# A change to a kernel

A Trainium2 kernel in raw Bass. Each change is traced through the code before it is run; then its result is given, and at the end why.

## The inputs

From the reference program:

~~~python
D_MODEL = 1024
BATCH = 1
SEQ = 128
DEPTH = 2
DEC_BATCH = 1
DEC_SEQ = 128
PAST_LEN = 128
GRID_W = 64
NA_HEADS = 8
NA_HEAD_DIM = 64
NA_WIDTH = NA_HEADS * NA_HEAD_DIM
NA_WIN_ROWS_MAX = 8
NA_WIN_COLS = 16
NA_QBLOCK_COLS = NA_WIN_COLS
NA_KBAND_COLS = 2 * NA_WIN_COLS
ROPE_BASE = 10000.0
CTX_QBLOCK = 128
SSM_HEADS = 8
SSM_HEAD_DIM = 64
SSM_INNER = SSM_HEADS * SSM_HEAD_DIM
SSM_GROUPS = 2
SSM_STATE = 64
SSM_CONV = 3
SSM_CONV_DIM = SSM_INNER + 2 * SSM_GROUPS * SSM_STATE
SSM_CHUNK = 128
GMLP_GROUPS = 4
GMLP_WIDTH = 512
GMLP_CHUNK = 128
GMLP_GROUP_DIM = GMLP_WIDTH // GMLP_GROUPS
N_BRANCHES = 3
MOE_GROUPS = 4
MOE_EXPERTS_PER_GROUP = 8
MOE_EXPERTS = MOE_GROUPS * MOE_EXPERTS_PER_GROUP
MOE_TOP_K = 2
MOE_D_FF = 256
DEEPNORM_ALPHA = (2 * DEPTH) ** 0.25
DEEPNORM_BETA = (8 * DEPTH) ** -0.25
LN_EPS = 1e-5
RMS_EPS = 1e-5
OFF_Q = 0
OFF_K = OFF_Q + NA_WIDTH
OFF_V = OFF_K + NA_WIDTH
OFF_Z = OFF_V + NA_WIDTH
OFF_XBC = OFF_Z + SSM_INNER
~~~

The reference program's inputs, by name, type and shape:

~~~text
x_prompt: float32 [1, 128, 1024]
x_sample: float32 [1, 128, 1024]
cache_k: float32 [1, 2, 8, 128, 64]
cache_v: float32 [1, 2, 8, 128, 64]
state_ssm: float32 [1, 2, 2, 8, 64, 64]
c: float32 [1, 1024]
c_ctx: float32 [1024]
w_ada: float32 [2, 1024, 6144]
b_ada: float32 [2, 6144]
w_in: float32 [2, 1024, 6928]
na_rpb: float32 [2, 8, 15, 31]
ssm_conv_w: float32 [2, 3, 768]
ssm_conv_b: float32 [2, 768]
ssm_a_log: float32 [2, 2, 8]
ssm_dt_bias: float32 [2, 2, 8]
ssm_d: float32 [2, 8]
ssm_norm_g: float32 [2, 512]
gmlp_ln_g: float32 [2, 512]
gmlp_ln_b: float32 [2, 512]
gmlp_ws: float32 [2, 4, 128, 128]
gmlp_bs: float32 [2, 4, 128]
w_branch: float32 [2, 3, 512, 1024]
w_o: float32 [2, 1024, 1024]
ln_g: float32 [2, 2, 1024]
ln_b: float32 [2, 2, 1024]
moe_w_coarse: float32 [2, 1024, 4]
moe_w_fine: float32 [2, 1024, 32]
moe_w1: float32 [2, 32, 1024, 256]
moe_w3: float32 [2, 32, 1024, 256]
moe_w2: float32 [2, 32, 256, 1024]
~~~

## The kernel

This version passes the check below. Parts that the changes do not touch are left out, as marked.

~~~python
from contextlib import ExitStack
import numpy as np
import concourse.bass as bass
from concourse import mybir
F32 = mybir.dt.float32
F32R = mybir.dt.float32r
BF16 = mybir.dt.bfloat16
I32 = mybir.dt.int32
ALU = mybir.AluOpType
ACT = mybir.ActivationFunctionType
X = mybir.AxisListType.X
P = 128
D = 1024
DC = D // P
L = 2
# ... lines 16 to 27 left out
E = 32
EG, EPG = 4, 8
# ... lines 30 to 33 left out
SLOTS = 4
PIECE = 2048
# ... lines 36 to 38 left out
def ada(l, pair, first=0, end=DC):
# ... lines 40 to 57 left out
SPLIT = [p for p in PIECES[0] if p[0] not in RAW_KINDS]
ORDER = (0, 2, 1)
PARTS = 3
NE = EG * EPG
BODY = [("up", 0, 0), ("up", 0, 1)]
for _e in range(1, NE):
    BODY += [("up", _e, 0), ("up", _e, 1), ("down", _e - 1)]
BODY += [("down", NE - 1)]
for _p in PIECES:
# ... lines 67 to 73 stand in the diff
    return sum(incs(pieces[i]) for i in range(k % SLOTS, k + 1, SLOTS))
LOAD_A = [[slot_count(p, k) for k in range(len(p))] for p in PIECES]
LOAD_B = [slot_count(BODY, k) for k in range(len(BODY))]
FULL_A = [a[-SLOTS:] for a in LOAD_A]
FULL_B = LOAD_B[-SLOTS:]
RAW_AT = [[p.index(key) for key in SPLIT] for p in PIECES]
WIDTH = [{"tail": 4 * TAIL, "router": DC * 36}.get(p[0], PIECE) for p in SPLIT]
class Loop:
    def __init__(self, a, b):
        self.a, self.b = a, b
        self.base = [sum(a[:l]) + l * ROUNDS * b for l in range(L + 1)]
    def mixer(self, l, n):
        return self.base[l] + n
    def moe(self, l, rnd, n):
        return self.base[l] + self.a[l] + rnd * self.b + n
N_LOAD = [Loop([FULL_A[l][i] for l in range(L)], FULL_B[i]) for i in range(SLOTS)]
N_SLOT = Loop([len(p) // SLOTS for p in PIECES], len(BODY) // SLOTS)
N_PART = Loop([len(SPLIT) // PARTS] * L, len(BODY) // PARTS)
N_E = Loop([0] * L, NE)
N_G = Loop([0] * L, EG)
ADA_BANK = 4
def make_plan(l):
# ... lines 96 to 124 left out
    def gates(b):
# ... lines 126 to 200 left out
for _plan in PLAN:
# ... lines 202 to 205 left out
    USE.append(_use)
    assert all(u[0] == USE[0][n][0] for n, u in _use.items())
    USES.append(_n)
SUM_BANK, UP_BANK, TURN_BANK = 4, 6, 7
PREP = 5
GATHER = [(UP_BANK, 0), (TURN_BANK, 0), (UP_BANK, 1), (TURN_BANK, 1), (SUM_BANK, 0)]
def prepared_at(i):
    g, e = i // EPG, i % EPG
    return (g + 1, e - 1) if g + 1 < EG and 1 <= e <= PREP else None
def turn_order():
    order = [("gather", 0, 1), ("gather", 0, 3)]
    for i in range(NE):
        if prepared_at(i):
            order.append(("gather",) + prepared_at(i))
        order.append(("hidden", i))
    return order
# ... lines 222 to 227 stand in the diff
def const_array():
    r = np.arange(P)
    out = {"ident": np.eye(P)}
    k, i = r[:, None], r[None, :]
    out["upto"] = k <= i
    out["since"] = k >= i
    out["after"] = k > i
    out["before"] = k < i
    qc, kc = r[:, None] % GRID_W, r[None, :] % GRID_W
# ... lines 237 to 248 left out
    out["iota"] = np.tile(np.arange(128.0), (P, 1))
# ... lines 250 to 259 left out
def hybrid_backbone(nc, A, O):
    with ExitStack() as ctx:
        def sb(name, shape):
            return ctx.enter_context(nc.sbuf_tensor(name, shape, F32))
        def sem(name):
            return ctx.enter_context(nc.semaphore(name))
        bank = [ctx.enter_context(nc.psum_tensor(f"bank{i}", [P, 512], F32)) for i in range(8)]
        raw = sb("raw", [P, SLOTS, PIECE])
        wh = [ctx.enter_context(nc.sbuf_tensor(f"wh{i}", [P, PIECE], F32R)) for i in range(PARTS)]
# ... lines 269 to 296 left out
        rtr = sb("rtr", [P, 2, 48])
        gates = sb("gates", [P, 2, E])
        rank = sb("rank", [P, 16])
        place = sb("place", [P, 2, 2])
        gsel = sb("gsel", [P, 2, EPG])
        gg = sb("gg", [P, 2, EPG])
        need = ctx.enter_context(nc.sbuf_tensor("need", [1, 1], I32))
# ... lines 304 to 337 left out
        qT, kT, cTk, S, pT, yTh, yTl, W, eb, ctS, cbm, lnrow = region(
            "turned", 14,
            ("qT", [HD, 4, P], F32, 0), ("kT", [HD, 4, P], F32, 2), ("cTk", [HD, 4, P], F32, 4),
            ("S", [P, 4, 2 * P], F32, 6),
            ("pT", [P, 2, 4, P], F32, 10),
            ("yTh", [P, BC, 2 * P], F32R, 0), ("yTl", [P, BC, 2 * P], F32R, 4),
# ... lines 344 to 347 left out
        xgh, xgl, selT = (xgh0, xgh1), (xgl0, xgl1), (selT0, selT1)
# ... lines 349 to 359 left out
        C, at = {}, 0
# ... lines 361 to 363 left out
        slot_full = [sem(f"slot_full{i}") for i in range(SLOTS)]
        slot_free = [sem(f"slot_free{i}") for i in range(SLOTS)]
        part_high = [sem(f"part_high{i}") for i in range(PARTS)]
        part_low = [sem(f"part_low{i}") for i in range(PARTS)]
        part_free = [sem(f"part_free{i}") for i in range(PARTS)]
        full = [sem(f"full{i}") for i in range(8)]
        free = [sem(f"free{i}") for i in range(8)]
# ... lines 371 to 432 left out
        need_ready = sem("need_ready")
        sel_ready = sem("sel_ready")
# ... lines 435 to 439 left out
        hidT_high = sem("hidT_high")
# ... lines 441 to 444 left out
        pe_waited = sem("pe_waited")
        pool_waited = sem("pool_waited")
        sp_waited = sem("sp_waited")
        act_waited = sem("act_waited")
        dve_waited = sem("dve_waited")
# ... lines 450 to 452 left out
        def bank_full(eng, l, name):
            b, n = USE[l][name]
            eng.wait_ge(full[b], N_BANK[b].mixer(l, n + 1))
            return bank[b]
        def bank_free(eng, l, name):
            b, n = USE[l][name]
            eng.wait_ge(free[b], N_BANK[b].mixer(l, n + 1))
            return bank[b]
        def fills(ins, name):
            ins.then_inc(full[USE[0][name][0]], 1)
        def frees(ins, name):
            ins.then_inc(free[USE[0][name][0]], 1)
        def loop_uses(b, l, rnd, n):
            return N_BANK[b].moe(l, rnd, n + 1)
        class Tally:
            def __init__(self, eng, rest=None, skipped=None):
                self.eng, self.sems, self.counts = eng, [], []
                self.rest, self.skipped = rest, skipped
            def of(self, sem):
                return sum(n for s, n in zip(self.sems, self.counts) if s is sem)
            def amount(self, sem, n):
                self.sems.append(sem)
                self.counts.append(n)
                if self.rest is not None and self.of(sem) == self.rest.of(sem):
                    return n + self.skipped.of(sem)
# ... lines 478 to 506 stand in the diff
                kind = piece[0]
                if kind == "ada":
                    at, pair, c = piece[1:]
                    w = lay(A["w_ada"], at).rearrange("(p c) n -> p c n", c=DC)
                    return w[:, c:c + 1, pair * PIECE:(pair + 1) * PIECE]
                if kind == "ws":
                    return lay(A["gmlp_ws"], l).rearrange("g i j -> i g j")
                w = lay(A["w_in"], l).rearrange("(p c) n -> p c n", c=DC)
                if kind in OFF and kind != "gate":
                    n = TAIL if kind == "tail" else 512
                    return w[:, 4 * piece[1]:4 * piece[1] + 4, OFF[kind]:OFF[kind] + n]
                if kind == "gate":
                    o = OFF["gate"] + piece[1] * D + piece[2] * 512
                    return w[:, 4 * piece[3]:4 * piece[3] + 4, o:o + 512]
                if kind == "branch":
                    n = piece[2]
                    return lay(A["w_branch"], l)[piece[1]].rearrange("(p c) n -> p c n", c=BC)[:, :, n * 512:(n + 1) * 512]
                if kind == "wo":
                    w = lay(A["w_o"], l).rearrange("(p c) n -> p c n", c=DC)
                    return w[:, 2 * piece[1]:2 * piece[1] + 2, :]
                return lay(A["router"], l).rearrange("(p c) n -> p c n", c=DC)
            sp.dma_start(cs[:, 0, :], A["c_ctx"].rearrange("(p c) -> p c", c=DC)).then_inc(cond_in, 16)
            sp.dma_start(cs[:, 1, :], A["c"][0].rearrange("(p c) -> p c", c=DC)).then_inc(cond_in, 16)
            def load(l, i):
                src = source(l, PIECES[l][i])
                n = src.shape[1] * src.shape[2]
                dst = raw[:, i % SLOTS, 0:n].rearrange("p (c n) -> p c n", n=src.shape[2])
                sp.wait_ge(slot_free[i % SLOTS], N_SLOT.mixer(l, i // SLOTS + 1))
                sp.dma_start(dst, src).then_inc(slot_full[i % SLOTS], 16)
            def expert_loads(l, rnd, first, end):
                for i in range(first, end):
                    kind, e, *h = BODY[i]
                    s = i % SLOTS
                    sp.wait_ge(slot_free[s], N_SLOT.moe(l, rnd, i // SLOTS + 1))
                    if kind == "up":
                        for n, w in enumerate(("moe_w1", "moe_w3")):
                            src = A[w][l, e].rearrange("(p c) f -> p (c f)", c=DC)
                            sp.dma_start(raw[:, s, n * 1024:(n + 1) * 1024],
                                         src[:, h[0] * 1024:(h[0] + 1) * 1024]).then_inc(slot_full[s], 16)
                    else:
                        sp.dma_start(raw[:, s, :], A["moe_w2"][l, e].rearrange("(p c) n -> p (c n)", c=2)).then_inc(slot_full[s], 16)
            for i in range(SLOTS):
                load(0, i)
            sp.dma_start(cst[:, :], A["consts"]).then_inc(once, 16)
            sp.dma_start(x[:, 0, :], A["x_prompt"][0]).then_inc(once, 16)
            sp.dma_start(x[:, 1, :], A["x_sample"][0]).then_inc(once, 16)
# ... lines 553 to 570 stand in the diff
                        if l < L - 1:
                            load(l + 1, i)
            sp.wait_ge(x_ready, 4 * L + 1)
            sp.dma_start(O["y_prompt"][0], x[:, 0, :]).then_inc(out_stored, 16)
            sp.wait_ge(x_ready, 4 * L + 2)
            sp.dma_start(O["y_sample"][0], x[:, 1, :]).then_inc(out_stored, 16)
            sp.wait_ge(out_stored, 32)
        N_PARAM = 10
        @block.gpsimd
        def _(pool):
            pool.sem_inc(stores_done, 1)
# ... lines 582 to 592 left out
            for l in range(L):
                pool.wait_ge(ln_used, 2 * l + 1)
                pool.sem_inc(pool_waited, 1)
# ... lines 596 to 606 left out
                pool.sem_inc(pool_waited, 1)
# ... lines 608 to 610 left out
                pool.sem_inc(pool_waited, 1)
# ... lines 612 to 614 left out
                pool.sem_inc(kv_stored, 1)
                def lay_gain(k):
                    pool.wait_ge(mod_ready, PAIRS * l + k + 2)
                    pool.sem_inc(pool_waited, 1)
# ... lines 619 to 624 left out
                pool.sem_inc(pool_waited, 1)
# ... lines 626 to 628 left out
                pool.sem_inc(pool_waited, 1)
                load_gain(0, gate)
                pool.wait_ge(merge_done, 3 * l + 3)
                pool.sem_inc(pool_waited, 1)
# ... lines 633 to 636 left out
                pool.sem_inc(pool_waited, 1)
                pool.dma_start(lnrow[:, :, :], lay(A["ln_rows"], l)[1].partition_broadcast(P)).then_inc(lnload, 16)
                pool.wait_ge(stored, l * 48 + 48)
                pool.sem_inc(stores_done, 1)
# ... lines 641 to 644 left out
        def _(pe):
            ident = C["ident"]
            owed = []
            def behind(ins):
                if owed:
                    ins.then_inc(*owed.pop())
# ... lines 651 to 656 left out
            def raw_piece(l, key):
                i = PIECES[l].index(key)
                pe.wait_ge(slot_full[i % SLOTS], N_LOAD[i % SLOTS].mixer(l, LOAD_A[l][i]))
# ... lines 660 to 681 left out
            def parts(l, key, width):
                i = SPLIT.index(key)
                pe.wait_ge(part_low[i % PARTS], N_PART.mixer(l, i // PARTS + 1))
# ... lines 685 to 694 left out
            def turn4(l, name, chunks, rows=P, width=P):
                b = bank_free(pe, l, name)
                if rows != P or width != P:
                    pe.sem_inc(pe_waited, 1)
# ... lines 699 to 760 left out
            for s in part_free:
                pe.sem_inc(s, 1)
# ... lines 763 to 766 left out
            for l in range(L):
                def turn_small():
# ... lines 769 to 773 left out
                    pe.sem_inc(pe_waited, 1)
# ... lines 775 to 865 left out
                for n in range(9):
# ... lines 867 to 876 left out
                    if n >= 1:
# ... lines 878 to 892 left out
                        if j == 3:
                            fills(ins, f"y{s}")
                            owed.append((y_sem, 1))
# ... lines 896 to 965 left out
                for s in range(2):
                    mm(t[:, 8:12], C["upto"], one[s], start=s == 0, stop=False)
                    ins = mm(t[:, 8:12], C["after"], one[s], start=False, stop=s == 1)
                fills(ins, "rank")
# ... lines 970 to 973 left out
                def loop_free(rnd, b, n):
                    pe.wait_ge(free[b], loop_uses(b, l, rnd, n))
                def gather(tally, rnd, g, j):
                    if j == 0:
                        pe.wait_ge(sel_ready, N_G.moe(l, rnd, g + 1))
                    b, n = gather_use(g, j)
                    loop_free(rnd, b, n)
                    if j < 4:
                        src, h = ((x2h, 0), (x2h, 1), (x2l, 0), (x2l, 1))[j]
                        for i in range(4):
                            for s in range(2):
                                a = src[:, s, (4 * h + i) * P:(4 * h + i + 1) * P]
                                ins = mm(bank[b][:, i * P:(i + 1) * P], a, selg[:, s, :], start=s == 0, stop=s == 1)
                    else:
                        for s in range(2):
                            turn(bank[b][:, s * P:(s + 1) * P], selg[:, s, :].bitcast(F32), ident)
# ... lines 990 to 996 stand in the diff
                        return [w[i % PARTS] for w in (wh, wl)]
                    def hand_back(key):
                        freed = part_free[BODY.index(key) % PARTS]
                        owed.append((freed, tally.amount(freed, 1)))
                    def up(i):
                        g, e = i // EPG, i % EPG
                        if e == 0:
                            pe.wait_ge(xg_act, N_G.moe(l, rnd, g) * 2 + 2)
                            pe.wait_ge(xg_dve, N_G.moe(l, rnd, g) * 2 + 2)
                        loop_free(rnd, UP_BANK, 2 + i)
                        o = bank[UP_BANK][:, :].rearrange("p (w f) -> p w f", w=2)
                        for h in range(2):
                            w = [p[:, :].rearrange("p (w c f) -> p c w f", w=2, c=4) for p in body_parts(("up", i, h))]
                            for c in range(4):
                                ins = mm3(o, [p[:, 4 * h + c, :] for p in (xgh[g % 2], xgl[g % 2])], [p[:, c] for p in w],
                                          h == 0 and c == 0, h == 1 and c == 3)
                            if h == 0:
                                hand_back(("up", i, 0))
                                if prepared_at(i):
                                    gather(tally, rnd, *prepared_at(i))
                        tally(ins, full[UP_BANK])
                        hand_back(("up", i, 1))
                    def turn_hidden(i):
                        loop_free(rnd, TURN_BANK, TURN_USE["hidden", i])
                        pe.wait_ge(hid_ready, N_E.moe(l, rnd, i + 1))
# ... lines 1022 to 1024 left out
                        tally(ins, full[TURN_BANK])
                    def down(i):
                        g, e = i // EPG, i % EPG
                        w = [p[:, :].rearrange("p (c n) -> p c n", c=2) for p in body_parts(("down", i))]
                        pe.wait_ge(hidT_low, N_E.moe(l, rnd, i + 1))
                        for n in range(2):
                            if e == 0:
                                loop_free(rnd, SUM_BANK + n, g + 1 - n)
                            for c in range(2):
                                ins = mm3(bank[SUM_BANK + n][:, :], [p[:, c, :] for p in (hTTh, hTTl)],
                                          [p[:, c, n * 512:(n + 1) * 512] for p in w], e == 0 and c == 0, e == EPG - 1 and c == 1)
                            if e == EPG - 1:
                                tally(ins, full[SUM_BANK + n])
                        hand_back(("down", i))
                    def scatter(g, last):
                        pe.wait_ge(selT_ready, N_G.moe(l, rnd, g + 1))
                        for n in range(2):
                            pe.wait_ge(yg_low, N_G.moe(l, rnd, g) * 2 + n + 1)
                            for s in range(2):
                                for yg in (ygh, ygl):
                                    ins = mm(bank[2 * s + n][:, :], selT[g % 2][:, s, :], yg[:, n * 512:(n + 1) * 512], start=False,
# ... lines 1046 to 1065 stand in the diff
            act.wait_ge(cond_in, 32)
            A_(tmp[:, 0:16].rearrange("p (s c) -> p s c", s=2), cs[:, :, :], ACT.Silu).then_inc(c_exp, 1)
            def take_row(l, pair, name):
                t = bank_full(act, l, name)
                at, k = (l + 1, 0) if name == "ada_next" else (l, pair)
                if PAIRS * at + k:
                    act.wait_ge(ada_turned, PAIRS * at + k)
                frees(A_(ada_row[:, :], t[:, :], ACT.Copy), name)
                act.drain().then_inc(ada_rows, 1)
            take_row(0, 0, "ada0")
            cut = [0] * L
            def convert_to(l, i):
                while cut[l] <= i:
                    j = cut[l]
                    r, c = RAW_AT[l][j] % SLOTS, j % PARTS
                    n = min(PIECE, WIDTH[j])
                    act.wait_ge(slot_full[r], N_LOAD[r].mixer(l, LOAD_A[l][RAW_AT[l][j]]))
                    act.wait_ge(part_free[c], N_PART.mixer(l, j // PARTS + 1))
                    A_(wh[c][:, 0:n], raw[:, r, 0:n], ACT.Copy).then_inc(part_high[c], 1)
                    cut[l] += 1
            for l in range(L):
# ... lines 1087 to 1089 left out
                def modulate(sec, which, n):
# ... lines 1091 to 1102 left out
                    for s in range(2):
                        if s:
                            act.wait_ge(hT_full, 2 * l + n + 1)
                        A_(hTh[:, :, s * P:(s + 1) * P], merged[:, s, :].rearrange("p (c t) -> p c t", c=DC),
                           ACT.Copy).then_inc(hT_high, 1)
# ... lines 1108 to 1113 left out
                def square_root(n):
                    act.wait_ge(var_ready, 4 * l + n + 1)
                    A_(root[:, :], root[:, :], ACT.Sqrt).then_inc(root_done, 1)
# ... lines 1117 to 1136 left out
                def branch_turned(b):
                    if b:
                        bank_full(act, l, f"br{ORDER[ORDER.index(b) - 1]}11")
                    for s in range(2):
                        t = bank_full(act, l, f"yT{b}{s}")
                        A_(yTh[:, :, s * P:(s + 1) * P], t[:, :].rearrange("p (c t) -> p c t", c=BC),
                           ACT.Copy).then_inc(turned_high, 1)
                def filled(n):
# ... lines 1145 to 1147 left out
                    if n in (3, 5):
                        for m in ((0, 1) if n == 3 else (2,)):
                            act.wait_ge(conv_done, 3 * l + m + 1)
                            A_(xbc[:, 2 * m:2 * m + 2, :], xbc[:, 2 * m:2 * m + 2, :], ACT.Silu).then_inc(xbc_ready, 1)
                    if n == 6:
# ... lines 1153 to 1156 left out
                        A_(dtx[:, 3], dtx[:, 2], ACT.Ln, bias=1.0).then_inc(dt_ln, 1)
# ... lines 1158 to 1190 left out
                A_(acs[:, 0, 16:32], acs[:, 0, 16:32], ACT.Exp).then_inc(rem_exp, 1)
# ... lines 1192 to 1221 left out
                for s in range(2):
                    for h in range(2):
                        t = bank_full(act, l, f"mT{s}{h}")
                        A_(hTh[:, 4 * h:4 * h + 4, s * P:(s + 1) * P], t[:, :].rearrange("p (c t) -> p c t", c=4),
                           ACT.Copy).then_inc(turned_high, 1)
# ... lines 1227 to 1230 left out
                    take_row(l, 0, "ada_next")
                for n in range(2):
                    act.wait_ge(rt_in, 2 * l + n + 1)
                    w = rtr[:, :, 0:4] if n == 0 else rtr[:, :, 40:41]
                    A_(w, w, ACT.Exp).then_inc(rt_exp, 1)
                    if n == 0:
                        for s in range(2):
                            for h in range(2):
                                name = f"x2h{s}{h}"
# ... lines 1240 to 1252 stand in the diff
                            act.wait_ge(full[b], loop_uses(b, l, rnd, g + 1 - n))
                            tally(A_(ygh[:, n * 512:(n + 1) * 512], bank[b][:, :], ACT.Copy), yg_high)
# ... lines 1255 to 1269 stand in the diff
                        tally(A_(sil[:, :], bank[UP_BANK][:, 0:FF], ACT.Silu), sil_done)
                        piece(3 * i + 3)
                        act.wait_ge(full[TURN_BANK], loop_uses(TURN_BANK, l, rnd, TURN_USE["hidden", i]))
                        tally(A_(hTTh[:, :, :], bank[TURN_BANK][:, 0:FF].rearrange("p (c t) -> p c t", c=2), ACT.Copy), hidT_high)
                        if i and e == 0:
                            summed(g - 1)
                        piece(3 * i + 4)
                        piece(3 * i + 5)
                        if i + 1 < NE and prepared_at(i + 1):
# ... lines 1279 to 1296 stand in the diff
        @block.vector
        def _(dve):
            V = nc.vector
            drain = dve.drain
            def tt(o, a, b, op):
                return V.tensor_tensor(o, a, b, op)
            for s in free + slot_free:
                dve.sem_inc(s, 1)
            dve.sem_inc(ln_used, 1)
# ... lines 1306 to 1310 left out
            dve.sem_inc(x_ready, 2)
            def inverse_root(l, n, var):
                V.tensor_scalar(root[:, :], var, EPS, None, ALU.add)
# ... lines 1314 to 1348 left out
            cut = [0] * L
            def convert_to(l, i):
                while cut[l] <= i:
                    j = cut[l]
                    r, c = RAW_AT[l][j] % SLOTS, j % PARTS
                    n = min(PIECE, WIDTH[j])
                    dve.wait_ge(part_high[c], N_PART.mixer(l, j // PARTS + 1))
                    low = wh[c][:, n:2 * n] if SPLIT[j][0] == "router" else wl[c][:, 0:n]
                    tt(low, raw[:, r, 0:n], wh[c][:, 0:n].bitcast(F32), ALU.subtract).then_inc(part_low[c], 1)
                    drain().then_inc(slot_free[r], 1)
                    cut[l] += 1
            for l in range(L):
# ... lines 1361 to 1592 left out
                for n in range(9):
                    if n < 8:
# ... lines 1595 to 1606 left out
                        if n >= 4:
                            gp = slice((j // 2) * HD, (j // 2 + 1) * HD)
                            dve.wait_ge(y_sem, 8 * l + n - 1)
                            tt(ctS[gp, n % 2], eb[gp], bc(xbc[gp, 5, P:2 * P], 1, 4), ALU.mult).then_inc(ct_done, 1)
# ... lines 1611 to 1664 left out
                dve.sem_inc(ln_used, 1)
# ... lines 1666 to 1674 left out
                def r_(a, b):
                    return rtr[:, :, a:b]
# ... lines 1677 to 1681 left out
                def first(a, n, rev, m):
                    tt(r_(a, a + n), r_(a, a + n), bc(C[rev], 1, 2), ALU.mult)
                    drain()
                    V.tensor_reduce(r_(m, m + 1), r_(a, a + n), X, ALU.max)
                    drain()
                    tt(r_(a, a + n), r_(a, a + n), r_(m, m + 1).to_broadcast([P, 2, n]), ALU.is_equal)
                    drain()
                first(8, 4, "rev4", 5)
                dve.sem_inc(onehot_ready, 1)
                for s in range(2):
                    tt(tmp[:, 512 + 32 * s:544 + 32 * s].rearrange("p (e g) -> p e g", g=4),
                       lg[:, s, 4:36].rearrange("p (g e) -> p e g", g=4), bc(rtr[:, s, 8:12], 1, 8), ALU.mult)
                drain()
                V.tensor_reduce(r_(16, 24), tmp[:, 512:576].rearrange("p (s e g) -> p s e g", s=2, g=4), X, ALU.add)
                drain()
                V.tensor_reduce(r_(6, 7), r_(16, 24), X, ALU.max)
                drain()
                tt(r_(24, 32), r_(16, 24), r_(6, 7).to_broadcast([P, 2, 8]), ALU.is_equal)
                drain()
                first(24, 8, "rev8", 5)
                V.scalar_tensor_tensor(out=r_(16, 24), in0=r_(24, 32), scalar=-BIG, in1=r_(16, 24), op0=ALU.mult, op1=ALU.add)
                drain()
                V.tensor_reduce(r_(7, 8), r_(16, 24), X, ALU.max)
                drain()
# ... lines 1706 to 1711 stand in the diff
                V.tensor_scalar(r_(42, 43), r_(40, 41), 1.0, None, ALU.add)
                drain()
                tt(r_(43, 44), r_(41, 42), r_(42, 43), ALU.mult)
                drain()
                V.reciprocal(r_(44, 45), r_(43, 44))
                drain()
                tt(r_(45, 46), r_(44, 45), r_(40, 41), ALU.mult)
                drain()
                tt(r_(24, 32), r_(24, 32), r_(44, 45).to_broadcast([P, 2, 8]), ALU.mult)
                tt(r_(32, 40), r_(32, 40), r_(45, 46).to_broadcast([P, 2, 8]), ALU.mult)
                drain()
                tt(r_(24, 32), r_(24, 32), r_(32, 40), ALU.add)
                drain()
# ... lines 1725 to 1754 stand in the diff
                        if j < 4:
                            h = j - 2
                            tally(V.tensor_copy(xgl[g % 2][:, 4 * h:4 * h + 4, :], bank[b][:, :].rearrange("p (c t) -> p c t", c=4)), free[b])
                            tally(drain(), xg_dve)
                        else:
                            V.tensor_copy(gg[:, g % 2, :], bank[b][:, 256:256 + EPG])
                            tally(V.tensor_copy(selT[g % 2][:, :, :], bank[b][:, 0:256].rearrange("p (s t) -> p s t", s=2)), free[b])
                            tally(drain(), selT_ready)
                    def summed(g):
                        for n in range(2):
                            b = SUM_BANK + n
                            dve.wait_ge(full[b], loop_uses(b, l, rnd, g + 1 - n))
                            dve.wait_ge(yg_high, N_G.moe(l, rnd, g) * 2 + (n + 1))
# ... lines 1768 to 1781 stand in the diff
                        tally(V.scalar_tensor_tensor(out=hid[:, :], in0=bank[UP_BANK][:, FF:2 * FF], scalar=gg[:, g % 2, e:e + 1],
                                                     in1=sil[:, :], op0=ALU.mult, op1=ALU.mult), free[UP_BANK])
                        tally(drain(), hid_ready)
                        piece(3 * i + 3)
                        dve.wait_ge(full[TURN_BANK], loop_uses(TURN_BANK, l, rnd, TURN_USE["hidden", i]))
                        dve.wait_ge(hidT_high, N_E.moe(l, rnd, i + 1))
                        tally(tt(hTTl[:, :, :], bank[TURN_BANK][:, 0:FF].rearrange("p (c t) -> p c t", c=2),
                                 hTTh[:, :, :].bitcast(F32), ALU.subtract), free[TURN_BANK])
                        tally(drain(), hidT_low)
# ... lines 1791 to 1813 stand in the diff
                dve.sem_inc(ln_used, 1)
_SHAPES = dict(y_prompt=(1, P, D), y_sample=(1, P, D), new_k=(1, L, HEADS, P, HD), new_v=(1, L, HEADS, P, HD),
               new_state=(1, L, 2, HEADS, HD, HD))
def kernel(**inputs):
    import numpy as _np
    import concourse.bacc as _bacc
    from concourse import mybir as _mybir
    from concourse.bass_utils import run_bass_kernel_spmd as _run
    a = {n: _np.ascontiguousarray(w) for n, w in inputs.items()}
    a["router"] = _np.concatenate([a.pop("moe_w_coarse"), a.pop("moe_w_fine")], 2)
    a["chan_rows"] = _np.concatenate([a.pop("ssm_conv_w").reshape(L, 18, P), a.pop("ssm_conv_b").reshape(L, 6, P), a.pop("gmlp_bs")], 1)
    a["head_rows"] = _np.concatenate([a.pop("ssm_dt_bias").reshape(L, 16), a.pop("ssm_a_log").reshape(L, 16), a.pop("ssm_d")], 1)
    a["rows3"] = _np.stack([a.pop("gmlp_ln_g"), a.pop("gmlp_ln_b"), a.pop("ssm_norm_g")], 1)
    a["ln_rows"] = _np.stack([a.pop("ln_g"), a.pop("ln_b")], 2)
# ... lines 1828 to 1838 left out
~~~

## The check

Each version is built for the chip and then run in the instruction-level simulator with its race detector on. The run must end, and the outputs must be finite and agree with the reference within bounds. A version can fail by a data race, a semaphore race, a deadlock, NaN or inf, wrong values, a read of memory that it has not written, or a refusal by the build. The simulator fills memory that was never written with NaN and refuses most reads of bytes that still belong to an earlier tile.

## Change 1, to the kernel above

~~~diff
--- before.py
+++ after.py
@@ -67,7 +67,6 @@
     assert len(_p) % SLOTS == 0 and [p for p in _p if p[0] not in RAW_KINDS] == SPLIT
 assert len(BODY) % SLOTS == 0 and len(SPLIT) % PARTS == 0 and len(BODY) % PARTS == 0
 ROUNDS = 2
-HEAD = NE - 4
 def incs(piece):
     return 32 if piece[0] == "up" else 16
 def slot_count(pieces, k):
@@ -222,6 +221,7 @@
 TURN_USE = {key: n for n, key in enumerate(turn_order())}
 def gather_use(g, j):
     return GATHER[j] if g == 0 else (TURN_BANK, TURN_USE["gather", g, j])
+ACT_FREES = [(b, sum(gather_use(g, j)[0] == b for g in range(EG) for j in range(2))) for b in (UP_BANK, TURN_BANK)]
 LOOP_USES = [0, 0, 0, 0, 1 + EG, EG, 2 + NE, len(TURN_USE)]
 N_BANK = [Loop([u[i] for u in USES], LOOP_USES[i]) for i in range(8)]
 CONST = dict(ident=128, upto=128, since=128, after=128, before=128, window=128, cos=64, sin=64, rev4=4, rev8=8, iota=128, pick=8)
@@ -478,29 +478,20 @@
                 return n
             def __call__(self, ins, sem, n=1):
                 ins.then_inc(sem, self.amount(sem, n))
-            def skip_others(self):
-                left = []
-                for s in self.skipped.sems:
-                    if not self.rest.of(s) and not any(s is t for t in left):
-                        left.append(s)
-                if left:
-                    self.eng.drain()
-                for s in left:
-                    self.eng.sem_inc(s, self.skipped.of(s))
-        def rounds(eng, waited, l, stream):
-            eng.sem_inc(waited, 1)
-            stream(Tally(eng), 0, 0, HEAD, False)
+        def rounds(eng, waited, l, begin, stream, freed=()):
+            begin(Tally(eng), 0)
             eng.wait_ge(need_ready, l + 1)
             eng.sem_inc(waited, 1)
             more = eng.value_load(need[0:1, 0:1], min_val=0, max_val=1)
             rest, skipped = Tally(eng), Tally(eng)
             with eng.If(more > 0):
-                stream(rest, 0, HEAD, NE, False)
-                stream(skipped, 1, 0, NE, True)
+                stream(rest, 0, False)
+                begin(skipped, 1)
+                stream(skipped, 1, True)
+            for b, n in freed:
+                skipped.amount(free[b], n)
             with eng.Else():
-                closing = Tally(eng, rest, skipped)
-                closing.skip_others()
-                stream(closing, 0, HEAD, NE, True)
+                stream(Tally(eng, rest, skipped), 0, True)
         @block.sync
         def _(sp):
             def source(l, piece):
@@ -553,18 +544,17 @@
             for l in range(L):
                 for i in range(SLOTS, len(PIECES[l])):
                     load(l, i)
-                sp.sem_inc(sp_waited, 1)
-                expert_loads(l, 0, 0, 3 * HEAD)
+                expert_loads(l, 0, 0, SLOTS)
                 sp.wait_ge(need_ready, l + 1)
                 sp.sem_inc(sp_waited, 1)
                 more = sp.value_load(need[0:1, 0:1], min_val=0, max_val=1)
                 with sp.If(more > 0):
-                    expert_loads(l, 0, 3 * HEAD, len(BODY))
+                    expert_loads(l, 0, SLOTS, len(BODY))
                     expert_loads(l, 1, 0, len(BODY))
                     for i in range(SLOTS if l < L - 1 else 0):
                         load(l + 1, i)
                 with sp.Else():
-                    expert_loads(l, 0, 3 * HEAD, len(BODY))
+                    expert_loads(l, 0, SLOTS, len(BODY))
                     for i in range(SLOTS):
                         sp.wait_ge(slot_free[i], N_SLOT.moe(l, 1, 1))
                         sp.sem_inc(slot_full[i], FULL_B[i])
@@ -990,7 +980,7 @@
                         for s in range(2):
                             ins = mm(bank[b][:, 256:256 + EPG], selg[:, s, :].bitcast(F32), gsel[:, s, :], start=s == 0, stop=s == 1)
                     tally(ins, full[b])
-                def stream(tally, rnd, first, end, final):
+                def stream(tally, rnd, final):
                     def body_parts(key):
                         i = BODY.index(key)
                         pe.wait_ge(part_low[i % PARTS], N_PART.moe(l, rnd, i // PARTS + 1))
@@ -1046,20 +1036,21 @@
                                              stop=last and yg is ygl, skip_group_check=True)
                                 if last:
                                     fills(ins, f"moe{s}{n}")
-                    if first == 0:
-                        for j in range(PREP):
-                            gather(tally, rnd, 0, j)
-                    for i in range(first, end):
+                    for j in range(PREP):
+                        gather(tally, rnd, 0, j)
+                    for i in range(NE):
                         up(i)
                         if i:
                             if i % EPG == 1 and i > 1:
                                 scatter(i // EPG - 1, False)
                             down(i - 1)
                         turn_hidden(i)
-                    if end == NE:
-                        down(NE - 1)
-                        scatter(EG - 1, final)
-                rounds(pe, pe_waited, l, stream)
+                    down(NE - 1)
+                    scatter(EG - 1, final)
+                def begin(tally, rnd):
+                    if owed:
+                        pe.drain().then_inc(*owed.pop())
+                rounds(pe, pe_waited, l, begin, stream)
         @block.scalar
         def _(act):
             A_ = nc.scalar.activation
@@ -1240,13 +1231,17 @@
                                 t = bank_full(act, l, name)
                                 frees(A_(x2h[:, s, h * 512:(h + 1) * 512], t[:, :], ACT.Copy), name)
                                 act.drain().then_inc(x2_ready, 1)
-                def stream(tally, rnd, first, end, final):
+                def begin(tally, rnd):
+                    convert(tally, rnd, 0)
+                def convert(tally, rnd, j):
+                    r, c = j % SLOTS, j % PARTS
+                    act.wait_ge(slot_full[r], N_LOAD[r].moe(l, rnd, LOAD_B[j]))
+                    act.wait_ge(part_free[c], N_PART.moe(l, rnd, j // PARTS + 1))
+                    tally(A_(wh[c][:, :], raw[:, r, :], ACT.Copy), part_high[c])
+                def stream(tally, rnd, final):
                     def piece(j):
                         if j < len(BODY):
-                            r, c = j % SLOTS, j % PARTS
-                            act.wait_ge(slot_full[r], N_LOAD[r].moe(l, rnd, LOAD_B[j]))
-                            act.wait_ge(part_free[c], N_PART.moe(l, rnd, j // PARTS + 1))
-                            tally(A_(wh[c][:, :], raw[:, r, :], ACT.Copy), part_high[c])
+                            convert(tally, rnd, j)
                     def summed(g):
                         for n in range(2):
                             b = SUM_BANK + n
@@ -1255,15 +1250,13 @@
                     def gathered(g, j):
                         b, n = gather_use(g, j)
                         act.wait_ge(full[b], loop_uses(b, l, rnd, n))
-                        tally(A_(xgh[g % 2][:, 4 * j:4 * j + 4, :], bank[b][:, :].rearrange("p (c t) -> p c t", c=4), ACT.Copy), free[b])
+                        A_(xgh[g % 2][:, 4 * j:4 * j + 4, :], bank[b][:, :].rearrange("p (c t) -> p c t", c=4), ACT.Copy).then_inc(free[b], 1)
                         tally(act.drain(), xg_act)
-                    if first == 0:
-                        piece(0)
-                        gathered(0, 0)
-                        gathered(0, 1)
-                        piece(1)
-                        piece(2)
-                    for i in range(first, end):
+                    gathered(0, 0)
+                    gathered(0, 1)
+                    piece(1)
+                    piece(2)
+                    for i in range(NE):
                         g, e = i // EPG, i % EPG
                         act.wait_ge(full[UP_BANK], loop_uses(UP_BANK, l, rnd, 2 + i))
                         act.wait_ge(free[UP_BANK], loop_uses(UP_BANK, l, rnd, 2 + i))
@@ -1279,18 +1272,17 @@
                             to, j = prepared_at(i + 1)
                             if j < 2:
                                 gathered(to, j)
-                    if end == NE:
-                        if final and l < L - 1:
-                            convert_to(l + 1, 0)
-                            cut[l + 1] = 0
-                        summed(EG - 1)
+                    if final and l < L - 1:
+                        convert_to(l + 1, 0)
+                        cut[l + 1] = 0
+                    summed(EG - 1)
                 for s in range(2):
                     for h in range(2):
                         name = f"x2l{s}{h}"
                         t = bank_full(act, l, name)
                         frees(A_(x2l[:, s, h * 512:(h + 1) * 512], t[:, :], ACT.Copy), name)
                         act.drain().then_inc(x2_ready, 1)
-                rounds(act, act_waited, l, stream)
+                rounds(act, act_waited, l, begin, stream)
                 if l < L - 1:
                     cut[l + 1] = 1
                 square_root(3)
@@ -1706,6 +1698,17 @@
                 tt(r_(32, 40), r_(16, 24), r_(7, 8).to_broadcast([P, 2, 8]), ALU.is_equal)
                 tt(r_(40, 41), r_(7, 8), r_(6, 7), ALU.subtract)
                 drain().then_inc(rt_in, 1)
+                t = bank_full(dve, l, "rank")
+                frees(V.tensor_copy(rank[:, 0:12], t[:, 0:12]), "rank")
+                drain()
+                tt(rank[:, 0:8].rearrange("p (s g) -> p s g", s=2), rank[:, 0:8].rearrange("p (s g) -> p s g", s=2), r_(8, 12), ALU.mult)
+                V.tensor_reduce(rank[:, 12:13], rank[:, 8:12], X, ALU.max)
+                drain()
+                V.tensor_reduce(place[:, :, 0:1], rank[:, 0:8].rearrange("p (s g) -> p s g", s=2), X, ALU.add)
+                V.tensor_scalar(need[0:1, 0:1], rank[0:1, 12:13], float(P), None, ALU.is_gt)
+                drain()
+                V.tensor_scalar(place[:, :, 1:2], place[:, :, 0:1], -float(P), None, ALU.add)
+                drain().then_inc(need_ready, 1)
                 first(32, 8, "rev8", 5)
                 dve.wait_ge(rt_exp, 2 * l + 2)
                 V.tensor_reduce(r_(41, 42), r_(0, 4), X, ALU.add)
@@ -1725,30 +1728,21 @@
                 for s in range(2):
                     tt(gates[:, s, :].rearrange("p (g e) -> p g e", g=4), bc(rtr[:, s, 24:32], 1, 4), bc(rtr[:, s, 8:12], 2, 8), ALU.mult)
                 drain()
-                t = bank_full(dve, l, "rank")
-                frees(V.tensor_copy(rank[:, 0:12], t[:, 0:12]), "rank")
-                drain()
-                tt(rank[:, 0:8].rearrange("p (s g) -> p s g", s=2), rank[:, 0:8].rearrange("p (s g) -> p s g", s=2), r_(8, 12), ALU.mult)
-                V.tensor_reduce(rank[:, 12:13], rank[:, 8:12], X, ALU.max)
-                drain()
-                V.tensor_reduce(place[:, :, 0:1], rank[:, 0:8].rearrange("p (s g) -> p s g", s=2), X, ALU.add)
-                V.tensor_scalar(need[0:1, 0:1], rank[0:1, 12:13], float(P), None, ALU.is_gt)
-                drain()
-                V.tensor_scalar(place[:, :, 1:2], place[:, :, 0:1], -float(P), None, ALU.add)
-                drain().then_inc(need_ready, 1)
-                def stream(tally, rnd, first, end, final):
+                def begin(tally, rnd):
+                    select(tally, rnd, 0)
+                def select(tally, rnd, g):
+                    for s in range(2):
+                        V.tensor_scalar(selg[:, s, :], C["iota"], place[:, s, rnd:rnd + 1], rtr[:, s, g + 8:g + 9],
+                                        ALU.is_equal, ALU.mult)
+                    V.tensor_copy(gsel[:, :, :], gates[:, :, g * EPG:(g + 1) * EPG])
+                    tally(drain(), sel_ready)
+                def stream(tally, rnd, final):
                     def piece(j):
                         if j < len(BODY):
                             r, c = j % SLOTS, j % PARTS
                             dve.wait_ge(part_high[c], N_PART.moe(l, rnd, j // PARTS + 1))
                             tally(tt(wl[c][:, :], raw[:, r, :], wh[c][:, :].bitcast(F32), ALU.subtract), part_low[c])
                             tally(drain(), slot_free[r])
-                    def select(g):
-                        for s in range(2):
-                            V.tensor_scalar(selg[:, s, :], C["iota"], place[:, s, rnd:rnd + 1], rtr[:, s, g + 8:g + 9],
-                                            ALU.is_equal, ALU.mult)
-                        V.tensor_copy(gsel[:, :, :], gates[:, :, g * EPG:(g + 1) * EPG])
-                        tally(drain(), sel_ready)
                     def gathered(g, j):
                         b, n = gather_use(g, j)
                         dve.wait_ge(full[b], loop_uses(b, l, rnd, n))
@@ -1768,14 +1762,12 @@
                             tally(tt(ygl[:, n * 512:(n + 1) * 512], bank[b][:, :],
                                      ygh[:, n * 512:(n + 1) * 512].bitcast(F32), ALU.subtract), free[b])
                             tally(drain(), yg_low)
-                    if first == 0:
-                        select(0)
-                        piece(0)
-                        for j in range(2, PREP):
-                            gathered(0, j)
-                        piece(1)
-                        piece(2)
-                    for i in range(first, end):
+                    piece(0)
+                    for j in range(2, PREP):
+                        gathered(0, j)
+                    piece(1)
+                    piece(2)
+                    for i in range(NE):
                         g, e = i // EPG, i % EPG
                         dve.wait_ge(full[UP_BANK], loop_uses(UP_BANK, l, rnd, 2 + i))
                         dve.wait_ge(sil_done, N_E.moe(l, rnd, i + 1))
@@ -1791,23 +1783,22 @@
                         if i and e == 0:
                             summed(g - 1)
                         if i == 0:
-                            select(1)
+                            select(tally, rnd, 1)
                             if rnd == 0 and l < L - 1:
                                 modulation(l, 0, "adaT_next")
                         if e == PREP + 1 and g + 2 < EG:
-                            select(g + 2)
+                            select(tally, rnd, g + 2)
                         piece(3 * i + 4)
                         piece(3 * i + 5)
                         if i + 1 < NE and prepared_at(i + 1):
                             to, j = prepared_at(i + 1)
                             if j >= 2:
                                 gathered(to, j)
-                    if end == NE:
-                        if final and l < L - 1:
-                            convert_to(l + 1, 0)
-                            cut[l + 1] = 0
-                        summed(EG - 1)
-                rounds(dve, dve_waited, l, stream)
+                    if final and l < L - 1:
+                        convert_to(l + 1, 0)
+                        cut[l + 1] = 0
+                    summed(EG - 1)
+                rounds(dve, dve_waited, l, begin, stream, ACT_FREES)
                 if l < L - 1:
                     cut[l + 1] = 1
                 residual("moe", 1)
~~~

### Trace

1. The hunks in order.
- `HEAD` is dropped.
- `ACT_FREES` is added: counts per bank for UP_BANK (6) and TURN_BANK (7).
- `skip_others` is removed. `rounds` takes `begin`, `stream` and `freed`. Only `begin` runs before the `need` read, and round 0 is emitted in both branches.
- SP loads `SLOTS` pieces before the branch instead of `3 * HEAD`, and one `sp_waited` increment goes.
- PE: the stream runs whole, and `begin` flushes `owed`.
- ACT: `begin` converts piece 0. `gathered` increments `free[b]` directly, outside the tally.
- DVE: the rank/place/need block moves up, before `first(32, ...)`. `begin` does `select(0)`, and `rounds` gets `ACT_FREES`.

2. `ACT_FREES`. `gather_use(0,0)` is UP_BANK and `gather_use(0,1)` is TURN_BANK; for g = 1, 2, 3, j = 0 and 1 both go to TURN_BANK. This gives (6, 1) and (7, 7).
DVE frees of bank 6 per round: gather (0,2) and 32 `hid` writes, 33. With ACT's 1 that is 34 = `2 + NE`.
DVE frees of bank 7: gather (0,3), then j = 2, 3, 4 of three groups (9), then 32 hidden turns, 42. With 7 that is 49. `turn_order` has 2 + 15 + 32 = 49. The totals match `LOOP_USES`.

3. Is the skipped round credited exactly once in Else? ACT's eight direct frees of round 0 run in either branch's code, and its round 1 frees exist only in If. `skipped.amount(free[b], n)` runs in Python after the If body and before the closing tally is made, so DVE's `skipped.of` is 34 for bank 6 and 49 for bank 7.
DVE's last free in Else adds 1 + 34 for bank 6 and 1 + 49 for bank 7. ACT no longer folds, so nothing is doubled. `amount` has `rest` None there and just records. Counts close.

4. Does the jump come too early? Bank 6's comes at i = 31, after `sil_done` for 31. ACT's wait `free[UP_BANK]` for use 33 was met by DVE's free at i = 30.
Bank 7's comes at hidden 31, after `hidT_high`, and ACT's last gather into bank 7, `(3,1)`, is at i = 18. PE's next wait on these banks belongs to layer 1. No bank is handed over while still being read.

5. `skip_others` served semaphores that `rest` never touched. Is any left now? `rest` covers the whole stream for i = 0..31, and only `begin` is outside it.
ACT's `begin` touches `part_high[0]`: `rest` has 31 (pieces 3..93), skipped has 32 with its own `begin`. The closing stream reaches 31 at piece 93 and adds 32. Total per layer is 1 + 31 + 32 = 64 = 2·32.
DVE's `begin` touches `sel_ready`: `rest` 3, skipped 4; the sum 1 + 3 + 4 = 8 = 2·EG. PE's `begin` uses no tally. No semaphore is skipped without a carrier.

6. Other folds in Else. PE `full[UP_BANK]` folds at `up(31)`; `part_free[c]` folds at the hand-backs of pieces 93, 94, 95; `slot_free[r]` folds at pieces 92..95 on DVE. SP's closing wait `slot_free[i] >= N_SLOT.moe(l, 1, 1)` is base + a + 24 + 1. The initial 1, plus 24 per round, gives 49 above the layer's base, so it passes only after that last fold. `xg_act` folds at `(3,1)`, `selT_ready` at `(3,4)`; each is the last group's own event. Nobody waits for a later round 0 event on them.

7. `owed` is Python state across branches. An entry left before `If` would be popped in one branch's code only. PE's `begin` emits `pe.drain().then_inc(*owed.pop())` before the branch, so that entry fires on both paths. The printed `behind` pops one entry per call, but the body of `mm` is left out. At the stream's end `hand_back(("down", 31))` is followed by the scatter's matmuls, so an entry is normally consumed there. More than one entry outstanding is not shown by the printed lines.

8. Moved DVE block. Inputs: bank "rank" (PE's matmuls of the one-hot, announced by `onehot_ready`), and `r_(8, 12)`, final after `first(8, 4, ...)`. Neither `first(32, ...)` nor the gates feed it. Within the block, `rank[:, 0:12]` is written, drained, masked and reduced; drain; `place[:, :, 0:1]` and `need`; drain; `place[:, :, 1:2]`; drain with `need_ready`. The in-place multiply touches columns 0:8 and the neighbouring reduce 8:12 into 12, disjoint. The same-engine read-after-write hazard that the Trainium skill's VectorE page warns of is covered by these drains.

9. Could the earlier `bank_full(dve, l, "rank")` form a cycle? DVE now waits for PE before `rt_exp`. The second `rt_in` increment is issued before that wait, so ACT's second Exp does not hang on DVE. ACT's `x2h` evacuations come after the first Exp, whose `rt_in` is earlier still. So PE's bank frees by ACT can proceed. PE's needs between lines 896 and 965 are left out; no printed one depends on the later DVE work. This closes as far as printed.

10. Start of the round. SP issues pieces 0..3, each waiting for `slot_free[s] >= N_SLOT.moe(l, 0, 1)`, which the mixer's slot releases supply. ACT's `begin` needs `slot_full[0]` at `LOAD_B[0]` = 32 (two DMAs of 16) and `part_free[0]`; the SP loads precede its branch. `need_ready` does not depend on ACT's `begin`. No engine waits for the branch of another in a ring.

11. Double emission of `modulation(l, 0, "adaT_next")` in `rest` and in the closing stream: one branch executes, so its increments happen once. Its body is left out. `convert_to(l + 1, 0)` resets `cut[l + 1] = 0` each time and is set to 1 after `rounds`, so both branches emit it.

12. WAR on `selg`: `begin(skipped, 1)` on DVE follows `gathered(3, 4)`, which waited for PE's last gather reading `selg`. `need` is rewritten in layer 1 after every engine's layer 0 stream, which follows its `value_load`. The dropped `sem_inc(waited)` calls precede no printed wait, and no printed line waits on these semaphores.

13. `scatter(EG - 1, final)` marks `stop` and calls `fills` once per executed path: round 1 in If, round 0 in Else. Earlier groups accumulate with `start=False` as before. The middle trip i = 9: `up(9)` prepares `(2, 0)`, then `scatter(0)`, `down(8)`, in the unchanged order.

14. The riskiest new access is bank 7 under shared freeing by ACT and DVE, with the fold moved to DVE. It is closed by `skipped.amount(free[b], n)` and the 49-use count. No fault follows from the printed lines; remaining risk lies in hidden PE and modulation code. The forecast is that the version passes.

Verdict before the run: it passes the check (chance of passing: 83 in 100).

### Result

The version passed the check. It also gave the right result on a Trainium2 chip.

## Why change 1 passed

A near version failed with a data race:

~~~text
PsumBankConflict: PSUM bank conflict (core 0): Activation READ(bank7) and the earlier PE WRITE(bank7) both use PSUM bank 7, partitions 0-31, and nothing orders them: the earlier instruction is PE instruction #2467 and engine Activation is only synchronized with PE instructions through #2448.
Prior Instruction I-8303 :  PE Matmult out=[dt.float32@bank7_set+384:[[512, 128], [1, 128]]] in=[dt.float32r@selg_68_set:[[256, 128], [1, 128]], dt.float32r@x2l_63_set+384:[[2048, 128], [1, 128]]] start_tensor_calc=True stop_tensor_calc=False tile_size=(128, 128) tile_position=(0, 0) 
[cut]
~~~

From that version to this one:

~~~diff
--- before.py
+++ after.py
@@ -222,4 +222,5 @@
 def gather_use(g, j):
     return GATHER[j] if g == 0 else (TURN_BANK, TURN_USE["gather", g, j])
+ACT_FREES = [(b, sum(gather_use(g, j)[0] == b for g in range(EG) for j in range(2))) for b in (UP_BANK, TURN_BANK)]
 LOOP_USES = [0, 0, 0, 0, 1 + EG, EG, 2 + NE, len(TURN_USE)]
 N_BANK = [Loop([u[i] for u in USES], LOOP_USES[i]) for i in range(8)]
@@ -478,5 +479,5 @@
             def __call__(self, ins, sem, n=1):
                 ins.then_inc(sem, self.amount(sem, n))
-        def rounds(eng, waited, l, begin, stream):
+        def rounds(eng, waited, l, begin, stream, freed=()):
             begin(Tally(eng), 0)
             eng.wait_ge(need_ready, l + 1)
@@ -488,4 +489,6 @@
                 begin(skipped, 1)
                 stream(skipped, 1, True)
+            for b, n in freed:
+                skipped.amount(free[b], n)
             with eng.Else():
                 stream(Tally(eng, rest, skipped), 0, True)
@@ -1045,5 +1048,8 @@
                     down(NE - 1)
                     scatter(EG - 1, final)
-                rounds(pe, pe_waited, l, lambda tally, rnd: None, stream)
+                def begin(tally, rnd):
+                    if owed:
+                        pe.drain().then_inc(*owed.pop())
+                rounds(pe, pe_waited, l, begin, stream)
         @block.scalar
         def _(act):
@@ -1245,5 +1251,5 @@
                         b, n = gather_use(g, j)
                         act.wait_ge(full[b], loop_uses(b, l, rnd, n))
-                        tally(A_(xgh[g % 2][:, 4 * j:4 * j + 4, :], bank[b][:, :].rearrange("p (c t) -> p c t", c=4), ACT.Copy), free[b])
+                        A_(xgh[g % 2][:, 4 * j:4 * j + 4, :], bank[b][:, :].rearrange("p (c t) -> p c t", c=4), ACT.Copy).then_inc(free[b], 1)
                         tally(act.drain(), xg_act)
                     gathered(0, 0)
@@ -1793,5 +1799,5 @@
                         cut[l + 1] = 0
                     summed(EG - 1)
-                rounds(dve, dve_waited, l, begin, stream)
+                rounds(dve, dve_waited, l, begin, stream, ACT_FREES)
                 if l < L - 1:
                     cut[l + 1] = 1
~~~

The delicate place is `free[TURN_BANK]`, incremented by ACT and DVE alike. The Else branch folds the skipped round's count into an engine's last increment, so where a later write relies on that count alone, the fold must sit on the bank's last user. ACT's last free of bank 7 is gather (3,1), long before the round ends; DVE's is hidden 31.

The near version used `tally(..., free[b])` in ACT's `gathered`, so in Else (3,1) also added the skipped 7. PE's gather (3,2), in `up(19)`, needs 33 frees above the start value; the lead let it go ahead before hidden 18 was released. The message's operands (`x2l` at +384, bank 7) are a j = 2 gather with g of at least 1, against an Activation read. Likely this is (3,2) against ACT's `hTTh` copy of hidden 18; the message names neither.

Now ACT frees with a plain `then_inc`, `skipped.amount(free[b], n)` gives its 1 (bank 6) and 7 (bank 7) to DVE, and the bank 7 jump comes at hidden 31, after `hidT_high`. The PSUM skill page demands such ordering per bank and quadrant.

In the earlier passing kernel `skip_others` also raised `free[TURN_BANK]` early, but from `HEAD` (trip 28) no gathers remain, and each later bank 7 write waits for `hid_ready`, which DVE issues after its previous turn.

The trace in hindsight. The forecast was right. Steps 3 and 4 decided the shared freeing of banks 6 and 7: the 34 and 49 counts and the late jump; step 7's flush of `owed` before the branch was needed too.

Step 4's "`(3,1)`, is at i = 18" is false for ACT: `prepared_at(i + 1)` issues it in trip 17; only PE does it in `up(18)`. Step 6's "gives 49 above the layer's base" drops the mixer part: the value is base + a + 49. Step 12's "precede no printed wait" is false as well: the increment dropped from `rounds` stood ahead of `eng.wait_ge(need_ready, l + 1)`, and SP's stood ahead of the `slot_free` waits in `expert_loads`; what holds is that no printed line waits on these semaphores.

Step 4 did not work out what an early fold by ACT would release; the near run shows it.

Steps 7, 9 and 11 leaned on left-out lines (`mm`, 896 to 965, `modulation`). The pass settles those doubts for the simulated inputs and the chip run; which branch ran is not printed.

To carry over. When a skipped round's semaphore counts are folded into one increment and two engines release the same PSUM bank, check that the fold sits on the release of the bank's last user, and trace the next write that relies on that count alone.
